# A change to a kernel

A Trainium2 kernel in Tile. Each change is traced through the code before it is run; then its result is given, and at the end why.

## The inputs

From the reference program:

~~~python
D_MODEL = 2048
BATCH = 1
SEQ = 256
DEPTH = 1
HEAD_DIM = 64
N_HEADS_SWA = 16
N_KV_SWA = 2
N_HEADS_FOX = 16
WINDOW = 128
BLOCK = 128
D_FF = 5632
CONV_WIDTH = 3
EPS = 1e-6
D_SWA = N_HEADS_SWA * HEAD_DIM
D_KV_SWA = N_KV_SWA * HEAD_DIM
D_FOX = N_HEADS_FOX * HEAD_DIM
D_MIX = D_SWA + D_FOX
D_IN = D_SWA + 2 * D_KV_SWA + 3 * D_FOX + N_HEADS_FOX
kernel_name = "hymba_swa_sink_fox_alibi_convffn"
_drawn_inputs = setup_inputs
def setup_inputs(seed: int = 0) -> dict:
    key = jax.random.key(seed)
    ks = jax.random.split(key, 17)
    f32 = jnp.float32
    nrm = lambda k, shape, s: jax.random.normal(k, shape, f32) * s
    gain = lambda k, n: 1.0 + 0.05 * jax.random.normal(k, (DEPTH, n), f32)
    return {
        "x": jax.random.normal(ks[0], (BATCH, SEQ, D_MODEL), f32),
        "pre_mix_g": gain(ks[1], D_MODEL),
        "w_in": nrm(ks[2], (DEPTH, D_MODEL, D_IN), D_MODEL ** -0.5),
        "b_forget": 2.0 + 0.5 * jax.random.normal(ks[3], (DEPTH, N_HEADS_FOX), f32),
        "sinks": nrm(ks[4], (DEPTH, N_HEADS_SWA), 1.0),
        "grp_swa_g": gain(ks[5], D_SWA),
        "grp_fox_g": gain(ks[6], D_FOX),
        "w_out": nrm(ks[7], (DEPTH, D_MIX, D_MODEL), D_MIX ** -0.5),
        "post_mix_g": gain(ks[8], D_MODEL),
        "pre_ffn_g": gain(ks[9], D_MODEL),
        "w_up": nrm(ks[10], (DEPTH, D_MODEL, 2 * D_FF), D_MODEL ** -0.5),
        "conv_w": nrm(ks[11], (DEPTH, CONV_WIDTH, 2 * D_FF), CONV_WIDTH ** -0.5),
        "conv_b": nrm(ks[12], (DEPTH, 2 * D_FF), 0.02),
        "w_down": nrm(ks[13], (DEPTH, D_FF, D_MODEL), D_FF ** -0.5),
        "post_ffn_g": gain(ks[14], D_MODEL),
    }
def setup_inputs(seed=0):
    import zlib
    import numpy as np
    out = dict(_drawn_inputs(seed))
    spreads = {}
    factors = {'conv_b': 3.541}
    for name, (base, spread) in spreads.items():
        noise = np.random.default_rng([zlib.crc32(name.encode()), seed]).standard_normal(out[name].shape)
        drawn = base * np.exp(spread * noise) if base else spread * noise
        out[name] = __import__('jax').numpy.asarray(drawn.astype(out[name].dtype))
    for name, factor in factors.items():
        out[name] = (out[name] * factor).astype(out[name].dtype)
    return out
~~~

## The kernel

This version passes the check below. Parts that the changes do not touch are left out, as marked.

~~~python
from contextlib import ExitStack
import concourse.bass as bass
import concourse.tile as tile
from concourse import mybir
from concourse._compat import with_exitstack
from concourse.masks import make_identity
F32 = mybir.dt.float32
F32R = mybir.dt.float32r
BF16 = mybir.dt.bfloat16
AF = mybir.ActivationFunctionType
ALU = mybir.AluOpType
AX = mybir.AxisListType
PSUM = bass.MemoryType.PSUM
DRAM = bass.MemoryType.DRAM
P = 128
S = 256
D = 2048
DFF = 5632
H = 16
KT = D // P
EPS = 1e-6
NEG = -1e30
FHALF = 22
HOLD = 6
SEVENS = (((0, 0, 1, 1, 2, 2), (0,) * 11), ((0, 0, 1, 1, 2), (0, 1, 2)))
STORED = ((0, 2, 10), (0, 0, 1), (0, 0, 3), (0, 0, 5), (1, 0, 1), (1, 0, 3), (1, 2, 0), (1, 2, 1), (1, 2, 2))
SUMS = (0, 768, 1536, 2304, None, 3328)
LOW = (14, 4, 4, 4)
ROOM = 112
@with_exitstack
def hybrid_layer(ctx: ExitStack, tc: tile.TileContext, x, pre_mix_g, w_in, b_forget, sinks,
# ... lines 32 to 35 left out
    xf, of = x[0], out[0]
    w_in, w_out, w_up, w_down = w_in[0], w_out[0], w_up[0], w_down[0]
    conv_w = conv_w[0]
    const = ctx.enter_context(tc.tile_pool(name="const", bufs=1))
    main = ctx.enter_context(tc.tile_pool(name="main", bufs=1))
    wp = ctx.enter_context(tc.tile_pool(name="wp", bufs=4))
    small = ctx.enter_context(tc.tile_pool(name="small", bufs=4))
    ps = ctx.enter_context(tc.tile_pool(name="ps", bufs=1, space=PSUM))
    small.tile([P, ROOM], F32, tag="room", bufs=1, name="room")
    ctx.enter_context(tc.manual_schedule(engines={mybir.EngineType.PE}))
    def bank(tag="acc"):
        return ps.tile([P, 512], F32, tag=tag, bufs=4, name="bank_" + tag)
    now, todo = [0], {}
    def tick():
        now[0] += 1
        for f in todo.pop(now[0], []):
            f()
    def later(n, f):
        todo.setdefault(now[0] + n, []).append(f)
    UNIT = 1024
    WB = 5
    loaded_last = [None]
    def w_load(src, a, c, pin=False, raw=None, after=False):
        if raw is None:
            raw = wp.tile([P, UNIT], F32, tag="raw", bufs=5, name="raw")
        i = sp.dma_start(raw[:, :a * c].rearrange("p (a c) -> p a c", a=a), src)
        before, loaded_last[0] = loaded_last[0], i
        if after:
            behind(i, before)
        if pin:
            tc.keep_in_program_order(i)
        return raw, a, c
    unit, period = [0], [2]
    def w_parts(n, keep=None, held=True):
        if keep and keep[0] is None:
            return keep[1]
        if keep:
            hi, lo = [keep[0].tile([P, UNIT], F32R, tag="h" + x, bufs=keep[1], name="w" + x)
                      for x in ("hi", "lo")]
            return hi[:, :n], lo[:, :n]
        pair = wp.tile([P, 2 * UNIT + 128], F32R, tag="pair", bufs=WB, name="wpair")
# ... lines 77 to 79 left out
        hi, lo = held or (0, 0)
        return pair[:, hi:hi + n], pair[:, UNIT + lo:UNIT + lo + n]
    def w_high(unit, keep=None, held=True):
        raw, a, c = unit
        n = a * c
        hi, lo = w_parts(n, keep, held)
        act.copy(hi, raw[:, :n])
        def low():
            dve.tensor_tensor(lo, raw[:, :n], hi.bitcast(F32), op=ALU.subtract)
        return [x.rearrange("p (a c) -> p a c", a=a) for x in (hi, lo)], low
    def w_split(unit, pin=False, keep=None, begun=None, between=None,
                held=True):
        raw, a, c = unit
        n = a * c
        hi, lo = begun or w_parts(n, keep, held)
# ... lines 95 to 106 left out
    def w_unit(src, a, c, keep=None):
        return w_split(w_load(src, a, c), keep=keep, held=False)
    def w_rows(w, k0, a, c0, c):
        return w[k0 * P:(k0 + a) * P, c0:c0 + c].rearrange("(a p) c -> p a c", p=P)
    ident = const.tile([P, P], F32, tag="ident", name="ident")
    make_identity(nc, ident)
    ones = const.tile([P, P], F32, tag="ones", name="ones")
    pool.memset(ones, 1.0)
    mhalf = const.tile([P, 16], F32, tag="mhalf", name="mhalf")[:, 0:1]
    pool.memset(mhalf, -0.5)
    gpre = const.tile([16, P], F32, tag="gpre", name="gpre")
    act.dma_start(gpre, pre_mix_g.rearrange("o (a p) -> (o a) p", p=P))
    const.tile([P, 112], F32, tag="room", name="room")
    x_in = main.tile([P, 2, D], F32, tag="x", name="x_in")
    xv = xf.rearrange("(t p) c -> p t c", p=P)
    first = [[], []]
    head = wp.tile([P, UNIT], F32, tag="raw", bufs=5, name="raw")
    for i in range(2):
        cs = slice(i * 256, (i + 1) * 256)
# ... lines 126 to 131 left out
    def first_load(c):
        cs = slice(c * 512, (c + 1) * 512)
        tc.keep_in_program_order(sp.dma_start(x_in[:, :, cs], xv[:, :, cs]))
        for i, c0 in enumerate((1024, 0)):
            first[i].append(w_load(w_rows(w_in, c * 4, 4, c0, 256), 4, 256, True))
    first_load(1)
    junk = main.tile([P, 512], BF16, tag="junk", bufs=1, name="junk")
    dve.memset(junk, 0.0)
    warm = bank()
    def warm_up(n):
        for i in range(n):
            pe.matmul(warm, junk[:, 0:P], junk, start=True, stop=True)
    warm_up(6)
    gcol = const.tile([P, 48], F32, tag="gcol", name="gcol")
# ... lines 146 to 148 left out
    def rstd_of(ssq, n, out_tag):
        v = small.tile([P, 1], F32, tag="rv", name="rv")
        dve.tensor_scalar(v, ssq, 1.0 / n, EPS, op0=ALU.mult, op1=ALU.add)
        r = small.tile([P, 1], F32, tag=out_tag, bufs=2, name=out_tag)
        pool.tensor_tensor(r, v, mhalf, op=ALU.pow)
        return r
    hT = main.tile([P, KT, 512], F32R, tag="hT", name="hT")
    def to_T(srcs, t0, n, g0, pin=False):
        for part in range(2):
            for kt, tb in srcs:
                hi = hT[:, kt, t0:t0 + n]
                gk = gcol[:, g0 + kt:g0 + kt + 1]
                if part == 0:
                    i = act.activation(hi, tb, AF.Copy, scale=gk)
                else:
                    i = dve.scalar_tensor_tensor(hT[:, kt, 256 + t0:256 + t0 + n], tb, gk,
                                                 hi.bitcast(F32), op0=ALU.mult, op1=ALU.subtract)
                if pin:
                    tc.keep_in_program_order(i)
    def diag_of(r):
        dg = small.tile([P, P], F32, tag="diag", bufs=2, name="diag")
        dve.tensor_scalar(dg, ident, r, None, op0=ALU.mult)
        return dg
    def row_of(dgs, bk):
        for t, dg in enumerate(dgs):
            pe.matmul(bk[:, t * P:(t + 1) * P], ones, dg, start=True, stop=True)
        return bk[:, 0:256]
    def unit_T(parts, u, banks, ticks=True, halves=False):
        hi, lo = parts
        def high(a):
            kt = u * 4 + a
            for m, b in enumerate(banks):
                pe.matmul(b, hi[:, a, m * P:(m + 1) * P], hT[:, kt, 0:512], start=(kt == 0),
                          stop=(kt == KT - 1))
        def low(a):
            for m, b in enumerate(banks):
                pe.matmul(b[:, 256:512], lo[:, a, m * P:(m + 1) * P],
                          hT[:, u * 4 + a, 0:256], start=False, stop=False)
# ... lines 187 to 202 left out
        def get(u):
            if u not in parts:
                parts[u] = w_split(w_load(w_rows(w, u * 4, 4, c0, 256), 4, 256))
            return parts[u]
        def high(u):
            hi = get(u)[0]
            for a in range(4):
                kt = u * 4 + a
                for m, b in enumerate(banks):
                    pe.matmul(b, hi[:, a, m * P:(m + 1) * P], hT[:, kt, 0:512], start=(kt == 0),
                              stop=(last == (0, kt)))
        def low(u):
            lo = get(u)[1]
            for a in range(4):
                for m, b in enumerate(banks):
                    pe.matmul(b[:, 256:512], lo[:, a, m * P:(m + 1) * P],
                              hT[:, u * 4 + a, 0:256], start=False,
                              stop=(last == (1, u * 4 + a)))
# ... lines 221 to 224 left out
    LONG = ((0, 1), (0, 1, 2, 3), (2, 3))
# ... lines 226 to 228 left out
        def get(u):
            if u not in parts:
                parts[u] = w_split(w_load(w_rows(w, u * 4, 4, c0, 256), 4, 256),
                                   held=(16, 80 if parts or runs[0] else 120))
            return parts[u]
# ... lines 234 to 247 left out
    LATE = ((), (0,), (0, 1), (1, 2, 3), (2, 3))
    def both(x, n):
        return x.unsqueeze(1).to_broadcast([P, 2, n])
    def mm3(b, lhs, t, hi, lo, cols, first, last):
        h, l = lhs[:, t * P:(t + 1) * P], lhs[:, 256 + t * P:256 + (t + 1) * P]
        for i, (a, r) in enumerate(((h, hi), (h, lo), (l, hi))):
            pe.matmul(b, a, r[:, cols], start=(first and i == 0), stop=(last and i == 2))
    def behind(made, first):
        tc.add_manual_dep(
            made.ins, first.ins.name,
            mybir.DependencyInfo(mybir.DependencyClass.NoSync, mybir.DependencyReason.DATA),
            reason="order")
    def split(hi, lo, src):
        high = act.copy(hi, src)
        dve.tensor_tensor(lo, src, hi.bitcast(F32), op=ALU.subtract)
        return high
    with tc.tile_pool(name="mixp", bufs=1) as mp:
        oT = [mp.tile([P, 512], F32R, tag="oT", bufs=16, name=f"oT{j}") for j in range(16)]
        sqs = mp.tile([P, 2, S], F32, tag="sqs", name="sqs")
        att = tc.tile_pool(name="att", bufs=1)
        ap = att.__enter__()
        rpre, dpre = [], []
        sqx = [small.tile([P, 4], F32, tag=f"sqx{t}", bufs=1, name=f"sqx{t}") for t in range(2)]
        def x_part(c, k2s, tag="att"):
            srcs = []
            for k2 in k2s:
                for j in range(2):
                    if tag == "acc" or j == 0:
                        tb = bank(tag)
                    kt = c * 4 + k2 * 2 + j
                    for t in range(2):
                        pe.transpose(tb[:, j * 256 + t * P:j * 256 + (t + 1) * P],
                                     x_in[:, t, kt * P:(kt + 1) * P], ident)
                    srcs.append((kt, tb[:, j * 256:(j + 1) * 256]))
            to_T(srcs, 0, 256, 0, True)
        squares = [(c, t) for c in range(4) for t in range(2)]
        def x_square(n):
            for _ in range(n):
                c, t = squares.pop(0)
                tc.keep_in_program_order(
                    act.activation(junk, x_in[:, t, c * 512:(c + 1) * 512], AF.Square,
                                   accum_out=sqx[t][:, c:c + 1]))
        scr = main.tile([P, 2 * D], F32, tag="y", name="scr")
        rowk, rowq, dist, u0, u1 = (scr[:, i * 256:(i + 1) * 256] for i in range(5))
        rot = [0]
        def scratch():
            rot[0] += 1
            i = 6 + rot[0] % 10
            return scr[:, i * 256:(i + 1) * 256]
        def rows_pre():
            rb = row_of(dpre, bank("att"))
            dve.tensor_copy(rowk, rb)
            act.activation(rowq, rb, AF.Copy, scale=0.125)
        begun = w_parts(UNIT)
        tc.keep_in_program_order(dve.tensor_copy(begun[0][:, 0:512], head[:, 0:512]))
# ... lines 303 to 306 left out
        for u in range(4):
            if u:
                parts = w_split(first[0][u], True)
            else:
                parts = w_split(first[0][u], True, begun=begun,
                                between=lambda: x_part(0, (1,), "acc"))
            if u < 2:
                first_load(u + 2)
            unit_T(parts, u, bkv, False, u == 0)
            if u:
                x_square((2, 3, 2)[u - 1])
            parts = w_split(first[1][u], True)
            if u == 0:
                x_square(1)
            if u < 3:
                x_part(u + 1, (0, 1))
            else:
                for t in range(2):
                    st = small.tile([P, 1], F32, tag="st", name="st")
# ... lines 326 to 330 left out
        gst = const.tile([32, P], F32, tag="gpre", name="gst")
# ... lines 332 to 334 left out
        bfb = const.tile([P, H], F32, tag="bfb", name="bfb")
        sp.dma_start(bfb, b_forget[0].partition_broadcast(P))
        snk = const.tile([P, H], F32, tag="snk", name="snk")
        sp.dma_start(snk, sinks[0].partition_broadcast(P))
        nsnk = const.tile([P, H], F32, tag="nsnk", name="nsnk")
        pool.tensor_scalar(nsnk, snk, -1.0, None, op0=ALU.mult)
        def gains():
            gb2 = bank("att")
            pe.transpose(gb2[:, :32], gst, ident[:32, :32])
            dve.tensor_copy(gcol[:, 16:48], gb2[:, :32])
        later(9, gains)
        pool.iota(dist, pattern=[[-1, 256]], base=P, channel_multiplier=1,
                  allow_small_or_imprecise_dtypes=True)
        pool.affine_select(out=dist, in_=dist, compare_op=ALU.is_ge, fill=-NEG, base=P,
                           pattern=[[-1, 256]], channel_multiplier=1)
        pool.affine_select(out=dist, in_=dist, compare_op=ALU.is_ge, fill=-NEG, base=-1,
                           pattern=[[1, 256]], channel_multiplier=-1)
        for u, base in ((u0, 0), (u1, -P)):
            pool.memset(u, 1.0)
            pool.affine_select(out=u, in_=u, compare_op=ALU.is_ge, fill=0.0, base=base,
                               pattern=[[1, 256]], channel_multiplier=-1)
        vpa = ap.tile([P, 2, 2, P], F32R, tag="vpa", name="vpa")
        vpb = main.tile([P, 2, 2, 8, P], F32R, tag="x", name="vpb")
        NK = 3
        keys = ap.tile([P, 2 * NK, S], F32R, tag="keys", name="keys")
        khi, klo = ([keys[:, i + n, :] for i in range(NK)] for n in (0, NK))
        halves = slice(0, 64), slice(64, 128)
        c_dram = tc.dram_tile([H, S], F32, name="c_dram")
        def evac_sum(b, dst, row):
            c = scratch()
            act.copy(c, b[:, 256:512])
            dve.tensor_tensor(dst, b[:, 0:256], c, op=ALU.add)
            pool.tensor_tensor(dst, dst, row, op=ALU.mult)
        def q_pair(b):
            q = scratch()
            evac_sum(b, q, rowq)
            qh = ap.tile([P, 256], F32R, tag="qh", bufs=6, name="qh")
            ql = ap.tile([P, 256], F32R, tag="ql", bufs=6, name="ql")
            split(qh, ql, q)
            return qh, ql
        def k_pair(b, i):
            k = scratch()
            evac_sum(b, k, rowk)
            split(khi[i], klo[i], k)
        tiles = (1, slice(0, 256)), (0, slice(256, 384))
        def attend(j, q, ki, values, table, h0, sink, at):
            qh, ql = q
            kh, kl = khi[ki], klo[ki]
            st = {}
            def scores():
                p = st["p"]
                sb = [bank("att") for _ in range(2)]
                passes = ((qh, kh), (ql, kh), (qh, kl))
                for cs, t, nk in ((slice(0, 256), 1, 256), (slice(256, 384), 0, P)):
                    for n, (a, b) in enumerate(passes):
                        for e, r in enumerate(halves):
                            pe.matmul(sb[e][:, cs], a[r, t * P:(t + 1) * P], b[r, 0:nk],
                                      start=(n == 0), stop=(n == 2))
                nm = small.tile([P, 2, 2], F32, tag="nm", name="nm")
                for t, cs in tiles:
                    for e in range(2):
                        dve.tensor_tensor_reduce(
                            p[:, e, cs], sb[e][:, cs], p[:, e, cs], -1.0,
                            nsnk[:, h0 + e:h0 + e + 1] if sink else -NEG,
                            ALU.add, ALU.min, nm[:, t, e:e + 1])
                rs = small.tile([P, 2, 2], F32, tag="rs", name="rs")
                if sink:
                    es = small.tile([P, 2, 2], F32, tag="es", name="es")
# ... lines 403 to 405 left out
                for t, cs in tiles:
                    for e in range(2):
                        act.activation(p[:, e, cs], p[:, e, cs], AF.Exp, bias=nm[:, t, e:e + 1],
                                       scale=-1.0, accum_out=rs[:, t, e:e + 1])
                if sink:
                    dve.tensor_tensor(rs, rs, es, op=ALU.add)
                dve.reciprocal(rs, rs)
                for t, cs in tiles:
                    for e in range(2):
                        dve.tensor_scalar(p[:, e, cs], p[:, e, cs], rs[:, t, e:e + 1], None,
                                          op0=ALU.mult)
            def transposes():
                p = st["p"]
                st["h"] = ap.tile([P, 2, 384], F32R, tag="ph", name="ph")
                st["l"] = ap.tile([P, 2, 384], F32R, tag="pl", name="pl")
                for e in range(2):
                    pb = bank("att")
                    for i, c in enumerate((256, 0, P)):
                        pe.transpose(pb[:, i * P:(i + 1) * P], p[:, e, c:c + P], ident)
                    split(st["h"][:, e, :], st["l"][:, e, :], pb[:, :384])
            def pv():
                ph, pl = st["h"], st["l"]
                o = bank("att")
                ov = o.rearrange("p (e q) -> p e q", e=2)
                passes = ((0, ph), (0, pl)) if sink else ((0, ph), (1, ph), (0, pl))
                for n, (hl, p) in enumerate(passes):
                    pe.matmul(ov, values(hl, 0), p[:, :, 0:256], start=(n == 0), stop=False)
                for n, (hl, p) in enumerate(passes):
                    pe.matmul(ov[:, :, P:256], values(hl, 1), p[:, :, 256:384], start=False,
                              stop=(n == len(passes) - 1))
                sq = ap.tile([P, 256], F32, tag="sqo", bufs=1, name="sqo")
                if sink:
                    half = ap.tile([64, 512], F32, tag="half", bufs=1, name="half")
                    act.copy(half, o[64:128, :])
                    ob = scratch()
                    for e in range(2):
                        cs = slice(e * 256, (e + 1) * 256)
                        dve.tensor_tensor(ob[e * 64:(e + 1) * 64, :], o[0:64, cs], half[:, cs],
                                          op=ALU.add)
                    g = gcol[:, 32 + j:33 + j]
                    hi, lo = oT[j][:, 0:256], oT[j][:, 256:512]
                    act.activation(hi, ob, AF.Copy, scale=g)
                    act.activation(sq, ob, AF.Square)
                    dve.scalar_tensor_tensor(lo, ob, g, hi.bitcast(F32), op0=ALU.mult,
                                             op1=ALU.subtract)
                for e in () if sink else range(2):
                    r = slice(e * 64, (e + 1) * 64)
                    g = gcol[r, 32 + j:33 + j]
                    hi, lo = oT[j][r, 0:256], oT[j][r, 256:512]
                    act.activation(hi, ov[r, e, :], AF.Copy, scale=g)
                    act.activation(sq[r, :], ov[r, e, :], AF.Square)
                    dve.scalar_tensor_tensor(lo, ov[r, e, :], g, hi.bitcast(F32), op0=ALU.mult,
                                             op1=ALU.subtract)
                acc = sqs[:, j // 8, :]
                if j % 8 == 0:
                    pool.tensor_copy(acc, sq)
                else:
                    pool.tensor_tensor(acc, acc, sq, op=ALU.add)
            def tables():
                st["p"] = ap.tile([P, 2, 384], F32, tag="p", bufs=2, name="p")
                table(st["p"])
            for n, f in zip((max(at[0] - 3, 1),) + at, (tables, scores, transposes, pv)):
                later(n, f)
        def swa_pair(p, q, at):
            def table(t):
                for e in range(2):
                    slope = 2.0 ** (-8.0 * (2 * p + e + 1) / H)
                    pool.tensor_scalar(t[:, e, 0:256], dist, -slope, None, op0=ALU.mult)
                    pool.tensor_scalar(t[:, e, 256:384], dist[:, P:256], -slope, None,
                                       op0=ALU.mult)
            attend(p, q, p // 4, lambda hl, t: vpa[:, t, p // 4, :], table, 2 * p, True, at)
        cq = ap.tile([P, 2, H], F32, tag="cq", name="cq")
        def fox_pair(p, q, ki, at):
            def table(t):
                cb = ap.tile([P, 2, 256], F32, tag="cb", bufs=2, name="cb")
                sp.dma_start(cb.rearrange("p e k -> p (e k)"),
                             c_dram[2 * p:2 * p + 2, :].rearrange("e k -> (e k)")
                             .partition_broadcast(P))
                for e in range(2):
                    h = 2 * p + e
                    pool.tensor_scalar(t[:, e, 0:256], cb[:, e, :], -1.0, cq[:, 1, h:h + 1],
                                       op0=ALU.mult, op1=ALU.add)
                    pool.tensor_scalar(t[:, e, 256:384], cb[:, e, 0:P], -1.0, cq[:, 0, h:h + 1],
                                       op0=ALU.mult, op1=ALU.add)
                v = t[:, :, P:384]
                pool.affine_select(out=v, in_=v, compare_op=ALU.is_ge, fill=NEG, base=0,
                                   pattern=[[0, 4], [-1, P]], channel_multiplier=1)
            attend(8 + p, q, ki, lambda hl, t: vpb[:, hl, t, p, :], table, 2 * p, False, at)
        def stages(n, m):
            return n, n + 4 + 4 * m, n + 8 + 4 * m
        def kv_a():
            k32 = scratch()
            evac_sum(bkv[0], k32, rowk)
            ksw = scratch()
            sp.dma_start(ksw[64:128, :], k32[0:64, :])
            sp.dma_start(ksw[0:64, :], k32[64:128, :])
            for i, (e_src, o_src) in enumerate(((k32, ksw), (ksw, k32))):
                for r, src in zip(halves, (e_src, o_src)):
                    split(khi[i][r, :], klo[i][r, :], src[r, :])
            v32 = scratch()
            evac_sum(bkv[1], v32, rowk)
            def v_T():
                vb = bank("att")
                for t in range(2):
                    pe.transpose(vb[:, t * P:(t + 1) * P], v32[:, t * P:(t + 1) * P], ident)
                vv = vb[:, :256].rearrange("p (t k d) -> p t k d", t=2, k=2)
                split(vpa[:, :, :, 0:64], vpa[:, :, :, 64:128], vv)
            later(3, v_T)
        kv_a()
# ... lines 515 to 522 left out
        z = ap.tile([P, 2, H], F32, tag="z", name="z")
        for p0, npair, cols in ((0, 3, 384), (3, 3, 384), (6, 2, 272)):
            b2 = [bank(), bank()]
            c0 = 3328 + p0 * P
            per = 3 if cols == 272 else 2
            for k0 in range(0, KT, per):
                na = min(per, KT - k0)
                hi, lo = w_unit(w_rows(w_in, k0, na, c0, cols), na, cols)
                for a in range(na):
                    kt = k0 + a
                    for t, b in enumerate(b2):
                        mm3(b[:, :cols], hT[:, kt, 0:512], t, hi[:, a, :], lo[:, a, :],
                            slice(0, cols), kt == 0, kt == KT - 1)
                    if kt % 4 != 0:
                        tick()
            for t, b in enumerate(b2):
                bv = b[:, :npair * P].rearrange("p (j c) -> p j c", c=P)
                vh, vl = vpb[:, 0, t, p0:p0 + npair, :], vpb[:, 1, t, p0:p0 + npair, :]
                act.activation(vh, bv, AF.Copy, scale=rpre[t])
                dve.scalar_tensor_tensor(vl, bv, rpre[t], vh.bitcast(F32), op0=ALU.mult,
                                         op1=ALU.subtract)
                if cols == 272:
                    dve.scalar_tensor_tensor(z[:, t, :], b[:, 256:272], rpre[t], bfb,
                                             op0=ALU.mult, op1=ALU.add)
        az = ap.tile([P, 2, H], F32, tag="az", name="az")
        act.activation(az, z, AF.Abs)
        act.activation(az, az, AF.Exp, scale=-1.0)
        act.activation(az, az, AF.Ln, bias=1.0)
        lf = ap.tile([P, 2, H], F32, tag="lf", name="lf")
        dve.scalar_tensor_tensor(lf, z, 0.0, az, op0=ALU.min, op1=ALU.subtract)
        def cumsum():
            cb0 = bank("att")
            pe.matmul(cb0[:H, 0:256], lf[:, 0, :], u0, start=True, stop=False)
            pe.matmul(cb0[:H, 0:256], lf[:, 1, :], u1, start=False, stop=True)
            cT = scr[0:H, 1280:1536]
            dve.tensor_copy(cT, cb0[:H, 0:256])
            sp.dma_start(c_dram, cT)
            cb1 = bank("att")
            pe.matmul(cb1[:, 0:H], u0[:, 0:P], lf[:, 0, :], start=True, stop=True)
            pe.matmul(cb1[:, H:2 * H], u0[:, P:256], lf[:, 0, :], start=True, stop=False)
            pe.matmul(cb1[:, H:2 * H], u1[:, P:256], lf[:, 1, :], start=False, stop=True)
            dve.tensor_copy(cq, cb1[:, 0:2 * H].rearrange("p (t h) -> p t h", t=2))
        later(7, cumsum)
        def group_rstd(i, into):
            gbk = bank("att")
            for t in range(2):
                pe.matmul(gbk[:, t:t + 1], sqs[:, i, t * P:(t + 1) * P], ones[:, 0:1],
                          start=True, stop=True)
            for t in range(2):
                into.append(rstd_of(gbk[:, t:t + 1], 1024, f"rg{i}{t}"))
        rstd_a, rstd_b = [], []
        later(18, lambda: group_rstd(0, rstd_a))
        for g in range(4):
            bq = [bank(), bank()]
# ... lines 577 to 580 left out
            for m in range(2):
                ki = (2 * g + m + 2) % NK
                k_pair(bk[m], ki)
                fox_pair(2 * g + m, qs[m], ki, stages(5, m))
        later(stages(5, 1)[2] + 5, lambda: group_rstd(1, rstd_b))
        mix_sb = main.tile([P, 2, D], F32, tag="y", name="mix_sb")
        mix = [[mix_sb[:, t, n * 512:(n + 1) * 512] for n in range(4)] for t in range(2)]
        def out_half(half, evac, chunks):
            for n in chunks:
                b2 = [bank(), bank()]
                for u in range(4):
                    hi, lo = w_unit(w_rows(w_out, half * 8 + u * 2, 2, n * 512, 512), 2, 512)
                    for a in range(2):
                        k = u * 2 + a
                        for t in range(2):
                            mm3(b2[t], oT[half * 8 + k], t, hi[:, a, :], lo[:, a, :],
                                slice(0, 512), k == 0, k == 7)
                        tick()
                for t, b in enumerate(b2):
                    evac(t, n, b)
        def evac_a(t, n, b):
            act.activation(mix[t][n], b, AF.Copy, scale=rstd_a[t])
        out_half(0, evac_a, range(4))
        att.__exit__(None, None, None)
        hold = tc.tile_pool(name="hold", bufs=1)
        hp = hold.__enter__()
        gbc = hp.tile([P, D], F32, tag="gbc", name="gbc_mix")
        sp.dma_start(gbc, post_mix_g[0].partition_broadcast(P))
        x_sb = main.tile([P, 2, D], F32, tag="x", name="x_sb")
        for t in range(2):
            sp.dma_start(x_sb[:, t, :], xf[t * P:(t + 1) * P, :])
        msq = [small.tile([P, 5], F32, tag=f"msq{t}", bufs=1, name=f"msq{t}") for t in range(2)]
        def evac_b(t, n, b, h=None):
            i, cs = (n, slice(0, 512)) if h is None else (4 if h else n,
                                                          slice(h * 256, h * 256 + 256))
            m = mix[t][n][:, cs]
            dve.scalar_tensor_tensor(m, b[:, cs], rstd_b[t], m, op0=ALU.mult, op1=ALU.add)
            act.activation(junk[:, cs], m, AF.Square, accum_out=msq[t][:, i:i + 1])
            pool.tensor_tensor(m, m, gbc[:, n * 512:(n + 1) * 512][:, cs], op=ALU.mult)
        out_half(1, evac_b, range(2))
        hT2 = main.tile([P, KT, 512], F32R, tag="hT", name="hT2")
        hT = hT2
        dffn, rmix = [], []
        sq2 = [small.tile([P, 4], F32, tag=f"sqm{t}", bufs=1, name=f"sqm{t}") for t in range(2)]
        def mix_rstd(t):
            st = small.tile([P, 1], F32, tag="st", name="st_m")
            dve.tensor_reduce(st, msq[t][:, 0:4 + t], axis=AX.X, op=ALU.add)
            rmix.append(rstd_of(st, D, f"rmix{t}"))
        def residual(t, n):
            xs = x_sb[:, t, n * 512:(n + 1) * 512]
            dve.scalar_tensor_tensor(xs, mix[t][n], rmix[t], xs, op0=ALU.mult, op1=ALU.add)
        def turn(t, n):
            tb = bank("att")
            for j in range(4):
                c = n * 512 + j * P
                pe.transpose(tb[:, j * P:(j + 1) * P], x_sb[:, t, c:c + P], ident)
            kts = [(n * 4 + j, tb[:, j * P:(j + 1) * P]) for j in range(4)]
            def high():
                for kt, b in kts:
                    act.activation(hT[:, kt, t * P:(t + 1) * P], b, AF.Copy,
                                   scale=gcol[:, 16 + kt:17 + kt])
            def low(some=slice(0, 4)):
                for kt, b in kts[some]:
                    dve.scalar_tensor_tensor(hT[:, kt, 256 + t * P:256 + (t + 1) * P], b,
                                             gcol[:, 16 + kt:17 + kt],
                                             hT[:, kt, t * P:(t + 1) * P].bitcast(F32),
                                             op0=ALU.mult, op1=ALU.subtract)
            return high, low
        def x_squares(t):
            for n in range(4):
                act.activation(junk, x_sb[:, t, n * 512:(n + 1) * 512], AF.Square,
                               accum_out=sq2[t][:, n:n + 1])
        def out_cols(n, t, cs):
            b = bank()
            for k, hi, lo in kept[n]:
                mm3(b[:, cs], oT[8 + k], t, hi, lo, cs, k == 0, k == 7)
            return b
# ... lines 658 to 675 left out
        def gate_unit(u):
            (hi, lo), low = w_high(w_load(w_rows(w_up, u * 4, 4, 0, 256), 4, 256))
            gate.extend((hi[:, i, :], lo[:, i, :]) for i in range(4))
            return low
# ... lines 680 to 707 left out
    with tc.tile_pool(name="ffn", bufs=1) as fp:
        cst = fp.tile([P, 512], F32, tag="s", name="cst")[0:88, :].rearrange("p (k c) -> p k c", k=4)
# ... lines 710 to 712 left out
        cw = fp.tile([P, 4, 88], F32, tag="cw", name="cw")
        rowf = fp.tile([P, 256], F32, tag="rowf", name="rowf")
        def ffn_tables():
            for t in range(2):
                st2 = small.tile([P, 1], F32, tag="st", name="st_x")
                dve.tensor_reduce(st2, sq2[t], axis=AX.X, op=ALU.add)
                dffn.append(diag_of(rstd_of(st2, D, f"rffn{t}")))
            def rows():
                cbk = bank("att")
                for k in range(4):
                    pe.transpose(cbk[:, k * 88:(k + 1) * 88], cst[:, k, :], ident[:88, :88])
                dve.tensor_copy(cw.rearrange("p k c -> p (k c)"), cbk[:, :352])
                dve.tensor_copy(rowf, row_of(dffn, bank("att")))
            return rows
        NU = 2
        ubuf = [fp.tile([P, 2, 258], F32, tag=f"u{i}", name=f"u{i}") for i in range(NU)]
        for u in ubuf:
            pool.memset(u[:, :, 0:2], 0.0)
        fp.tile([P, 16], F32, tag="gap", name="gap")
        cnt = [0]
        x_dram = tc.dram_tile([2 * P, D], F32, name="x_dram")
        def rows_of(b):
            u = ubuf[cnt[0] % NU]
            cnt[0] += 1
            if type(b) is list:
                for m, x in enumerate(b):
                    c = fp.tile([P, 256], F32, tag="cs", bufs=1, name="cs")
# ... lines 740 to 746 left out
        def conv(u, ch, y):
            act.activation(y, u[:, 2:258], AF.Identity, bias=cw[:, 3, ch:ch + 1],
                           scale=cw[:, 2, ch:ch + 1])
            dve.scalar_tensor_tensor(y, u[:, 1:257], cw[:, 1, ch:ch + 1], y, op0=ALU.mult,
                                     op1=ALU.add)
            dve.scalar_tensor_tensor(y, u[:, 0:256], cw[:, 0, ch:ch + 1], y, op0=ALU.mult,
                                     op1=ALU.add)
            return y
# ... lines 755 to 762 left out
                def load(j=j, b=b):
                    b.append(room())
                    for a in range(2):
                        tc.keep_in_program_order(
                            sp.dma_start(b[0][:, 2 * a:2 * a + 2, :], src[:, a, :, j]))
                def add(b=b):
                    x = b[0]
                    for y, p, q in ((x[:, 0:2], x[:, 0:2], x[:, 1:4:2]),
                                    (x[:, 3], x[:, 3], x[:, 0]), (x[:, 2], x[:, 2], x[:, 3])):
                        tc.keep_in_program_order(dve.tensor_tensor(y, p, q, op=ALU.add))
                def store(j=j, b=b):
                    tc.keep_in_program_order(sp.dma_start(t[:, :, j], b[0]))
# ... lines 775 to 779 left out
            def v(x, t):
                return x.rearrange("p (h t c) -> p h t c", h=2, t=2)[:, :, t, :]
            def each(kts):
                for kt in kts:
                    for m, b in enumerate(banks):
                        yield kt, b, slice(m * P, (m + 1) * P)
            def gate_high(t, *kts):
                for kt, b, ms in each(range(*kts)):
                    pe.matmul(v(b, t), gate[kt][0][:, ms], v(hT[:, kt, 0:512], t),
                              start=(t == 0 and kt == 0), stop=False)
            def gate_low(u):
                for kt, b, ms in each(range(u * 4, u * 4 + 4)):
                    pe.matmul(b[:, 256:512], gate[kt][1][:, ms], hT[:, kt, 0:256],
                              start=False, stop=(kt == KT - 1))
# ... lines 794 to 809 left out
        ysq = [small.tile([P, 5], F32, tag=f"ysq{t}", bufs=1, name=f"ysq{t}") for t in range(2)]
        gbf = None
        def g_tile(j):
            return fp.tile([P, 512], F32R, tag="G", bufs=FHALF, name=f"G{j}")[:, 0:512]
        G = [[g_tile(j) for j in range(FHALF)], []]
# ... lines 815 to 817 left out
        def sums_at(half, u):
            at, w = SUMS[min(u, 5)], 384 if u < least[half] or u > 5 else 512
            if not sums:
                sums.extend([main.tile([P, 4096], F32R, tag="x", name="sums"),
                             fp.tile([P, UNIT], F32R, tag="gb1", name="more")])
            if u == FHALF // 2 - 1:
                x, w = sums[2], 512
            else:
                x = sums[1][:, 0:2 * w] if at is None else sums[0][:, at:at + 2 * w]
            return w, x[:, :w], x[:, w:]
        def parts_of(half, k, t):
            return G[half][k][:, t * P:(t + 1) * P], G[half][k][:, 256 + t * P:256 + (t + 1) * P]
        def sums_of(half, u):
            w, hi, lo = sums_at(half, u)
            x = [(hi[:, i:i + P], lo[:, i:i + P]) for i in range(0, w, P)]
            return x if w == 512 else x + [parts_of(half, u * 2, 1)]
        kept_sums = {}
        def late_sums(u):
            v = kept_sums[u]
            if u == FHALF // 2 - 1:
                sums.append(fp.tile([P, UNIT], F32R, tag="gb2", name="late"))
                pool.dma_start(sums[2], v)
                return
            w, hi, lo = sums_at(0, u)
            x = sums[0][:, SUMS[5]:SUMS[5] + 2 * w].rearrange("p (h c) -> p h c", h=2)
            z = G[0][u * 2].rearrange("p (h t c) -> p h t c", h=2, t=2)[:, :, 1, :]
            v = v.rearrange("p (h c) -> p h c", h=2)
            pool.dma_start(x, v[:, :, 0:w])
            pool.dma_start(z, v[:, :, w:512])
        gains, downs, LAST = [], [], FHALF // 2 - HOLD
        def down(half, t, n, b, gain=None):
            ys = y_sb[:, t, n * 512:(n + 1) * 512]
            downs.append(dve.tensor_tensor(ys, b, ys, op=ALU.add))
            if half:
                act.activation(junk, ys, AF.Square, scale=D ** -0.5,
                               accum_out=ysq[t][:, n:n + 1])
                (gain or pool.tensor_tensor)(
                    ys, ys, gbf[n // 2][:, n % 2 * 512:(n % 2 + 1) * 512], op=ALU.mult)
        def products(b, held, hi, lo, opened, closes=False):
            for i, (x, r) in enumerate(((held[0], hi), (held[0], lo), (held[1], hi))):
                pe.matmul(b, x, r, start=b not in opened and not i,
                          stop=closes and i == 2)
            opened.append(b)
        latest = [None]
        def split_into(dst, src, n):
            hi, lo = (x[:, :n * 512] for x in dst)
            latest[0] = split(hi, lo, src[:, :n * 512])
            return [(hi[:, i:i + 512], lo[:, i:i + 512]) for i in range(0, n * 512, 512)]
        def add(top, low, first=None):
            b11, b12, b21, b22 = (x[:, i:i + 512] for x in (top, low) for i in (0, 512))
            for y, p, q in ((b11, b11, b12), (b12, b12, b22), (b22, b22, b11), (b21, b21, b22)):
                made = dve.tensor_tensor(y, p, q, op=ALU.add)
                if first and y is b11:
                    behind(made, first)
        def room_of(early, tag, bufs, name):
            if early:
                return early.pop(0)
            return tag and fp.tile([P, UNIT], F32, tag=tag, bufs=bufs, name=name)
# ... lines 876 to 909 left out
        def four(half, n, u, pair, opened):
            hi, lo = w_unit(w_rows(w_down, half * FHALF + u * 2, 2, n * 512, 512), 2, 512)
            for i in range(2):
                for t in range(2):
                    products(pair[t], parts_of(half, u * 2 + i, t), hi[:, i, :], lo[:, i, :], opened,
                             u == FHALF // 2 - 1 and i == 1)
        def fold(half, n, a, c, d, f):
# ... lines 917 to 924 left out
            else:
                s = fp.tile([P, 512], F32, tag="s", name="s")
# ... lines 927 to 935 left out
        def gated(us, c0, yy):
            gates = []
            for m, u in enumerate(us):
                gates.append(conv(u, c0 // P + m, yy[:, m, :]))
            return gates
        def gelu(gates):
            for y in gates:
                act.activation(y, y, AF.Gelu_apprx_tanh)
        def valued(us, c0, yy, gates):
            ys = [conv(u, 44 + c0 // P + m, yy[:, 2 + m, :]) for m, u in enumerate(us)]
            for y, x in zip(ys, gates):
                dve.tensor_tensor(y, y, x, op=ALU.mult)
            return ys
        def sums_of_y(half, g, ys):
            s = fp.tile([P, 512], F32, tag="s", name="s")
            (a11, a21), (a12, a22) = [(y[:, 0:P], y[:, P:256]) for y in ys]
            s2, s3, s4, s1 = (s[:, i * P:i * P + P] for i in range(4))
            if g < least[half]:
                s1 = a21
            pool.tensor_tensor(s3, a11, a21, op=ALU.subtract)
            pool.tensor_tensor(s1, a21, a22, op=ALU.subtract)
            pool.tensor_tensor(s2, s1, a11, op=ALU.subtract)
            pool.tensor_tensor(s4, a12, s2, op=ALU.add)
            return s
        def split_G(half, g, m, y):
            gt = G[half][g * 2 + m]
            split(gt[:, 0:256], gt[:, 256:512], y)
        def split_sums(half, g, s):
            w, *parts = sums_at(half, g)
            split(*parts, s[:, :w])
        def keep_sums(g, s):
            x = fp.tile([P, UNIT], F32R, tag="gb2", name="late")
            high = split(x[:, 0:512], x[:, 512:1024], s)
            if latest[0]:
                behind(high, latest[0])
            kept_sums[g] = tc.dram_tile([P, UNIT], F32R, name="s_dram")
            pool.dma_start(kept_sums[g], x)
        def joined():
# ... lines 974 to 991 left out
            def load():
                if wanted:
                    loaded.append(w_load(*wanted.pop(0)))
            def unit(held=False):
                x = w_split(loaded.pop(0), held=held)
                load()
                return x
            def held_unit(u):
                return unit((16, 80 if u else 120))
            def rows(u):
                return [w_load(w_rows(w_down, u * 2 + i, 1, 1024, 1024), 1, 1024,
                               raw=fp.tile([P, UNIT], F32, tag=f"gb{2 - 2 * i}", name=x),
                               after=not u and not i)[0]
                        for i, x in enumerate(("top", "low"))]
            def begin(u, w11, w21, w22):
                products(a, parts_of(0, u * 2, 0), *w11, opened, u == final)
                products(b, parts_of(0, u * 2 + 1, 0), *w21, opened, u == final)
                products(e, sums_of(0, u)[2], *w22, opened, u == final)
            def end(u, t1, t3, t4, t2):
                s2, s3, s4, s1 = sums_of(0, u)
                products(d, s1, *t1, opened, u == final)
                products(f, s3, *t3, opened, u == final)
                products(c, s2, *t2, opened, u == final)
                products(g7, parts_of(0, u * 2 + 1, 1), *t4, opened, u == final)
            def two(x, n):
                hi, lo = (v.rearrange("p a c -> p (a c)") for v in x)
                return [(hi[:, i:i + 512], lo[:, i:i + 512]) for i in range(0, n * 512, 512)]
# ... lines 1019 to 1025 left out
            for g in range(steps + 1):
# ... lines 1027 to 1067 left out
                yy = fp.tile([P, 4, 256], F32, tag="yy", bufs=2, name="yy")
# ... lines 1069 to 1091 left out
        for half in range(2):
# ... lines 1093 to 1096 left out
            for g in range(0 if half else FHALF // 2):
# ... lines 1098 to 1107 left out
                yy = fp.tile([P, 4, 256], F32, tag="yy", bufs=2, name="yy")
# ... lines 1109 to 1124 left out
                if not g:
                    four_of = main.tile([P, 4, 4, 256], F32, tag="y", name="staged")
# ... lines 1127 to 1131 left out
            if half == 1:
                rest = main.tile([P, KT, 512], F32R, tag="hT", name="rest")
# ... lines 1134 to 1136 left out
            if not half:
                four_of = main.tile([P, 4, UNIT], F32, tag="y", name="early")
                early = [four_of[:, i] for i in range(4)]
            for n in (0, 2) if half else (0,):
# ... lines 1141 to 1146 left out
                for i in range(FHALF // 2 - len(at)):
# ... lines 1148 to 1158 left out
                    if not half and i == 0:
                        early.clear()
                        y_sb = main.tile([P, 2, D], F32, tag="y", name="y_sb")
# ... lines 1162 to 1165 left out
                    if i == max((0, *at)):
                        if gains:
                            past = small.tile([P, 1], F32, tag="ry", bufs=2, name="past")
# ... lines 1169 to 1179 left out
                if half and not tail:
                    gbf = [fp.tile([P, UNIT], F32, tag=f"gb{i}", name=f"gbc_ffn{i}")
# ... lines 1182 to 1191 left out
        def before_last(t, n):
            st = small.tile([P, 1], F32, tag="st", name="st_y")
            dve.tensor_reduce(st, ysq[t][:, 0:n], axis=AX.X, op=ALU.add)
            v = small.tile([P, 1], F32, tag="rv", name="rv")
            dve.tensor_scalar(v, st, EPS, None, op0=ALU.add)
            return v
        def rstd_y(t, n, v):
            v2 = small.tile([P, 1], F32, tag="rv", name="rv")
            dve.tensor_tensor(v2, ysq[t][:, n:n + 1], v, op=ALU.add)
            r = small.tile([P, 1], F32, tag="ry", bufs=2, name="ry")
            pool.tensor_tensor(r, v2, mhalf, op=ALU.pow)
            return r
        def square(t, i, b, cs):
            act.activation(junk[:, cs], b[:, cs], AF.Square, scale=D ** -0.5,
                           accum_out=ysq[t][:, i:i + 1])
        def gained(ys, b, cs):
            dve.tensor_tensor(ys, b[:, cs], gbf[1][:, 512:][:, cs], op=ALU.mult)
        def finish(t, cs, r, q, y=None):
            dve.scalar_tensor_tensor(y_sb[:, t, cs], y_sb[:, t, cs] if y is None else y, r,
                                     x_sb[:, t, cs], op0=ALU.mult, op1=ALU.add)
            q.dma_start(of[t * P:(t + 1) * P, cs], y_sb[:, t, cs])
        held = []
# ... lines 1214 to 1227 left out
        x_sb = main.tile([P, 2, D], F32, tag="x", name="x_end")
# ... lines 1229 to 1240 left out
        last = fp.tile([P, 256], F32, tag="cs", bufs=1, name="last")
# ... lines 1242 to 1259 left out
_INS = ['x', 'pre_mix_g', 'w_in', 'b_forget', 'sinks', 'grp_swa_g', 'grp_fox_g', 'w_out',
        'post_mix_g', 'pre_ffn_g', 'w_up', 'conv_w', 'conv_b', 'w_down', 'post_ffn_g']
_OUTS = [((1, 256, 2048), 'float32')]
def kernel(**inputs):
# ... lines 1264 to 1270 left out
    for name in _INS:
        a = _np.ascontiguousarray(inputs[name])
        arrays[f"in_{name}_dram"] = a
        args.append(nc.dram_tensor(f"in_{name}_dram", a.shape, _mybir.dt.from_np(a.dtype), kind="ExternalInput").ap())
    for i, (shape, dtype) in enumerate(_OUTS):
        dt = _mybir.dt.from_np(_np.dtype(dtype))
        args.append(nc.dram_tensor(f"out_{i}_dram", shape, dt, kind="ExternalOutput").ap())
# ... lines 1278 to 1283 left out
~~~

## The check

Each version is built for the chip and then run in the instruction-level simulator with its race detector on. The run must end, and the outputs must be finite and agree with the reference within bounds. A version can fail by a data race, a semaphore race, a deadlock, NaN or inf, wrong values, a read of memory that it has not written, or a refusal by the build. The simulator fills memory that was never written with NaN and refuses most reads of bytes that still belong to an earlier tile. Tile gives a tile its slot at its first write; tiles of one tag take their slots in the order in which the code first writes them, while other ready work may be reordered; a deadlock over slots is found when the kernel is built. The race detector takes semaphore waits and drains, with what follows from them, as order. Queue order serves between TensorE's matmuls and transposes, except in the row-tile case below; on another engine it does not order a compute instruction's write after an earlier compute instruction's read, whatever the distance. It also counts as data races, when nothing orders them, two engines on one PSUM bank and 32-partition quadrant, reads included; two matmuls from different row tiles of one tiling mode into one bank and quadrant; and two Pool instructions in which different Q7 cores both read or both write the same 16 partitions, the cores being counted from each operand's start partition. A wait on an engine's compute instruction covers its earlier compute instructions. Most reads of SBUF or PSUM bytes last written under another tensor's name are refused, padding included.

## Change 1, to the kernel above

~~~diff
--- before.py
+++ after.py
@@ -354,7 +354,7 @@
             pool.affine_select(out=u, in_=u, compare_op=ALU.is_ge, fill=0.0, base=base,
                                pattern=[[1, 256]], channel_multiplier=-1)
         vpa = ap.tile([P, 2, 2, P], F32R, tag="vpa", name="vpa")
-        vpb = main.tile([P, 2, 2, 8, P], F32R, tag="x", name="vpb")
+        vpb = main.tile([P, 2, H, P], F32R, tag="x", name="vpb")
         NK = 3
         keys = ap.tile([P, 2 * NK, S], F32R, tag="keys", name="keys")
         khi, klo = ([keys[:, i + n, :] for i in range(NK)] for n in (0, NK))
@@ -427,35 +427,24 @@
                 ph, pl = st["h"], st["l"]
                 o = bank("att")
                 ov = o.rearrange("p (e q) -> p e q", e=2)
-                passes = ((0, ph), (0, pl)) if sink else ((0, ph), (1, ph), (0, pl))
-                for n, (hl, p) in enumerate(passes):
-                    pe.matmul(ov, values(hl, 0), p[:, :, 0:256], start=(n == 0), stop=False)
-                for n, (hl, p) in enumerate(passes):
-                    pe.matmul(ov[:, :, P:256], values(hl, 1), p[:, :, 256:384], start=False,
-                              stop=(n == len(passes) - 1))
+                for e, to in ((slice(0, 2), ov),) if sink else ((0, ov[:, 0]), (1, ov[:, 1])):
+                    for n, (t, x) in enumerate(((0, ph), (0, pl), (1, ph), (1, pl))):
+                        pe.matmul(to[..., P * t:256], values(e, t),
+                                  x[:, e, 256 * t:256 + P * t], start=(n == 0), stop=(n == 3))
                 sq = ap.tile([P, 256], F32, tag="sqo", bufs=1, name="sqo")
-                if sink:
-                    half = ap.tile([64, 512], F32, tag="half", bufs=1, name="half")
-                    act.copy(half, o[64:128, :])
-                    ob = scratch()
-                    for e in range(2):
-                        cs = slice(e * 256, (e + 1) * 256)
-                        dve.tensor_tensor(ob[e * 64:(e + 1) * 64, :], o[0:64, cs], half[:, cs],
-                                          op=ALU.add)
-                    g = gcol[:, 32 + j:33 + j]
-                    hi, lo = oT[j][:, 0:256], oT[j][:, 256:512]
-                    act.activation(hi, ob, AF.Copy, scale=g)
-                    act.activation(sq, ob, AF.Square)
-                    dve.scalar_tensor_tensor(lo, ob, g, hi.bitcast(F32), op0=ALU.mult,
-                                             op1=ALU.subtract)
-                for e in () if sink else range(2):
-                    r = slice(e * 64, (e + 1) * 64)
-                    g = gcol[r, 32 + j:33 + j]
-                    hi, lo = oT[j][r, 0:256], oT[j][r, 256:512]
-                    act.activation(hi, ov[r, e, :], AF.Copy, scale=g)
-                    act.activation(sq[r, :], ov[r, e, :], AF.Square)
-                    dve.scalar_tensor_tensor(lo, ov[r, e, :], g, hi.bitcast(F32), op0=ALU.mult,
-                                             op1=ALU.subtract)
+                half = ap.tile([64, 512], F32, tag="half", bufs=1, name="half")
+                act.copy(half, o[64:128, :])
+                ob = scratch()
+                for e in range(2):
+                    cs = slice(e * 256, (e + 1) * 256)
+                    dve.tensor_tensor(ob[e * 64:(e + 1) * 64, :], o[0:64, cs], half[:, cs],
+                                      op=ALU.add)
+                g = gcol[:, 32 + j:33 + j]
+                hi, lo = oT[j][:, 0:256], oT[j][:, 256:512]
+                act.activation(hi, ob, AF.Copy, scale=g)
+                act.activation(sq, ob, AF.Square)
+                dve.scalar_tensor_tensor(lo, ob, g, hi.bitcast(F32), op0=ALU.mult,
+                                         op1=ALU.subtract)
                 acc = sqs[:, j // 8, :]
                 if j % 8 == 0:
                     pool.tensor_copy(acc, sq)
@@ -473,7 +462,7 @@
                     pool.tensor_scalar(t[:, e, 0:256], dist, -slope, None, op0=ALU.mult)
                     pool.tensor_scalar(t[:, e, 256:384], dist[:, P:256], -slope, None,
                                        op0=ALU.mult)
-            attend(p, q, p // 4, lambda hl, t: vpa[:, t, p // 4, :], table, 2 * p, True, at)
+            attend(p, q, p // 4, lambda e, t: vpa[:, t, p // 4, :], table, 2 * p, True, at)
         cq = ap.tile([P, 2, H], F32, tag="cq", name="cq")
         def fox_pair(p, q, ki, at):
             def table(t):
@@ -490,7 +479,7 @@
                 v = t[:, :, P:384]
                 pool.affine_select(out=v, in_=v, compare_op=ALU.is_ge, fill=NEG, base=0,
                                    pattern=[[0, 4], [-1, P]], channel_multiplier=1)
-            attend(8 + p, q, ki, lambda hl, t: vpb[:, hl, t, p, :], table, 2 * p, False, at)
+            attend(8 + p, q, ki, lambda e, t: vpb[:, t, 2 * p + e, :], table, 2 * p, False, at)
         def stages(n, m):
             return n, n + 4 + 4 * m, n + 8 + 4 * m
         def kv_a():
@@ -536,8 +525,9 @@
                     if kt % 4 != 0:
                         tick()
             for t, b in enumerate(b2):
-                bv = b[:, :npair * P].rearrange("p (j c) -> p j c", c=P)
-                vh, vl = vpb[:, 0, t, p0:p0 + npair, :], vpb[:, 1, t, p0:p0 + npair, :]
+                bv = b[:, :npair * P].rearrange("p (h c) -> p h c", c=64)
+                heads = slice(2 * p0, 2 * (p0 + npair))
+                vh, vl = vpb[:, t, heads, 0:64], vpb[:, t, heads, 64:128]
                 act.activation(vh, bv, AF.Copy, scale=rpre[t])
                 dve.scalar_tensor_tensor(vl, bv, rpre[t], vh.bitcast(F32), op0=ALU.mult,
                                          op1=ALU.subtract)
~~~

### Trace

1. The hunks in order.
   - Hunk 1 changes `vpb` from `[P, 2, 2, 8, P]` to `[P, 2, H, P]`, F32R, pool `main`, tag `x`.
   - Hunk 2a changes the PV matmuls in `pv`: four passes, once with both heads for sink pairs and once per head for fox pairs. They write one `att` bank.
   - Hunk 2b makes the evacuation for sink pairs (`half`, `scratch()`, `ob`, full-height `oT` writes) serve fox pairs also. The tags are `half`, `sqo` and `oT`, and the tile is `scr` (pool `main`, tag `y`).
   - Hunks 3 and 4 change the lambdas: `vpa[:, t, p // 4, :]` and `vpb[:, t, 2 * p + e, :]`.
   - Hunk 5 changes the writes of `vpb`: per-head hi in columns 0:64, lo in 64:128.

2. Size and shape of `vpb`. The old free size is 2*2*8*128 = 4096 elements, and the new one is 2*16*128 = 4096. There is no growth. `bv` has shape [128, 2*npair, 64]. For p0=0, `heads` is 0:6 (six heads, 384 columns). For p0=3 it is 6:12. For p0=6 with npair=2 it is 12:16, with 256 of the 272 columns. Together the three trips write heads 0..15 for t=0 and t=1, hi and lo. The read `vpb[:, t, 2 * p + e, :]` reaches at most 2*7+1 = 15. Every byte that is read has a writer under the name `vpb`.

3. Do the head columns agree? The old layout put head 2p in columns 0:64 of pair p and head 2p+1 in 64:128. Splitting the same columns by c=64 gives index 2p+e. The stationary operand for one head is now [128 keys, hi 64 | lo 64], so the output has hi products on partitions 0:64 and lo products on 64:128. Adding the halves gives the head's output, as is already done for `vpa`. The values are consistent.

4. The matmul ranges. `transposes` fills `ph` with query tile 0 / key block 0 at 0:128, query tile 1 / key block 0 at 128:256, and query tile 1 / key block 1 at 256:384. With t=0 the slices are `to[..., 0:256]` and `x[:, e, 0:256]`. With t=1 they are `to[..., 128:256]` and `x[:, e, 256:384]`. The widths are 256 and 128 per head on both sides, and key block t meets `values(e, t)`. For sink pairs e is `slice(0, 2)`, which gives [128, 2, 256] and [128, 2, 128]. These match.

5. Does the second `start` in the fox bank spoil the first head? For e=0 four matmuls run to stop on columns 0:256. Then e=1 starts on columns 256:512 of the same bank. The Trainium skill's PSUM page states that `first_mm` clears the has_written bits of the whole 2 KiB bank but leaves the data. Head 0 receives no later accumulation, so its sums remain. Head 1 overwrites 256:512 first and then adds to those bits. All 512 columns on all 128 partitions are written before `act.copy(half, o[64:128, :])` reads them.

6. The evacuation. `half` is [64, 512] and is written completely. `dve.tensor_tensor` reads `o[0:64, cs]` from PSUM and `half` from SBUF, so only one tensor input is in PSUM. `ob` is written on partitions 0:64 for head 0 and 64:128 for head 1, which is the arrangement that `oT[8 + p]` had before. `gcol[:, 32 + j]` supplies both heads' gains. `sq` is filled on all partitions. The arithmetic holds.

7. Rotation of `scratch()`. The slots are 6..15, ten of them. `ob` is consumed before another `scratch()` call, within the same `pv`. `q`, `k` and their `c` are also consumed at once. `cT` is at columns 1280:1536, slot 5, outside the rotation. No live value is overwritten by the extra calls.

8. How long does `scr` now live? `scr = main.tile([P, 2 * D], F32, tag="y", ...)` comes from a pool with bufs=1. The next tile of the tag is `mix_sb = main.tile([P, 2, D], F32, tag="y", ...)`, whose first write is in `evac_a`. Before the change, the last fox-phase use of `scr` was in `q_pair` and `k_pair`, inside `for g in range(4)` and ahead of `out_half(0, ...)`. The fox branch of `pv` read PSUM directly. Now each fox `pv` writes and reads `scr`. When do the last ones fire?

9. Call the tick count at the end of g=3 T. `fox_pair(2 * g + m, ..., stages(5, m))` with g=3 registers:
   - pair 6 (m=0): scores T+5, transposes T+9, pv T+13;
   - pair 7 (m=1): scores T+5, transposes T+13, pv T+17.

   No printed tick lies between these calls and `out_half(0, evac_a, range(4))`. That function ticks once per k, eight times per chunk: n=0 covers T+1..T+8, n=1 covers T+9..T+16, n=2 covers T+17..T+24. The `evac_a` calls for n=0 come after tick T+8 and make the first write to `mix_sb`. Pair 6's `pv` fires in chunk 1, and pair 7's in chunk 2 after that chunk's k=0 matmuls. So `scr` is accessed after `mix_sb` is first written in code order.

10. Could Tile delay `evac_a` on ACT until both `pv` calls are done? The slot of tag `y` is released only after every accessor of `scr`, pair 7's `ob` included. ACT may be reordered, but TensorE is under `manual_schedule(engines={mybir.EngineType.PE})`, so its instructions keep code order. The `acc` banks have bufs=4. Chunk 0 takes two and chunk 1 takes two. Chunk 2 needs two more, and its first matmul needs a bank that chunk 0 or chunk 1 returns. Chunk 0's banks are read only by `evac_a` for n=0, and chunk 1's by `evac_a` for n=1. Both write `mix_sb`.

11. The cycle in full:
    - chunk 2's k=0 matmul waits for an `acc` bank;
    - the bank waits for an `evac_a`;
    - `evac_a` waits for the `y` slot;
    - the slot waits for the last access of `scr`, pair 7's `ob`;
    - `ob` needs pair 7's PV matmuls, which sit on TensorE behind chunk 2's k=0 matmul.

    Pair 6 alone (tick T+13, chunk 1) would not close the cycle, since chunk 1 has banks of its own. Pair 7 at T+17 does. No other order of ACT, VectorE or Pool work removes it.

12. Other places. `half` and `sqo` are allocated in `ap`, and pair 7's `pv` is issued before `att.__exit__`, which comes after tick T+32. The `p` and `cb` tags are untouched. Whether `to[...]` with an ellipsis is accepted by an access pattern is not shown by any line; its meaning is otherwise plain.

13. The weighing. The layout and the numbers of the new PV path hold, and the PSUM group order is safe. The lifetime of `scr` overlaps that of its successor in a one-slot tag, and the in-order TensorE stream together with four `acc` banks makes that a closed wait on every schedule. The forecast is a deadlock over slots, found while the kernel is built. The remaining doubt is small and concerns the ellipsis and left-out lines.

Verdict before the run: it deadlocks (chance of passing: 4 in 100).

### Result

The version deadlocked.

~~~text
DeadlockException: Deadlock detected!
Tile x_sb_3410 (needed by I-3411, InstDMACopy from kernel.py::601) is waiting for a slot of tag 'x' of pool 'main' (bufs=1); all of that tag's slots are held by vpb_434.
Tile mix_sb_2944 (needed by I-3111, InstActivation from kernel.py::592) is waiting for a slot of tag 'y' of pool 'main' (bufs=1); all of that tag's slots are held by scr_137.
Tile bank_acc_3231 (needed by I-3238, InstMatmult from kernel.py::254) is waiting for a slot of tag 'acc' of pool 'ps' (bufs=4); all of that tag's slots are held by bank_acc_2945, bank_acc_2946, bank_acc_3113, bank_acc_3114.
Tile wpair_3353 (needed by I-3354, InstTensorCopy from kernel.py::100) is waiting for a slot of tag 'pair' of pool 'wp' (bufs=5); all of that tag's slots are held by wpair_3235, wpair_3270, wpair_3287, wpair_3315, wpair_3336.
Tile raw_3451 (needed by I-3452, InstDMACopy from kernel.py::61) is waiting for a slot of tag 'raw' (without tag= or offset=, a tile's tag is its name) of pool 'wp' (bufs=5); all of that tag's slots are held by raw_3351, raw_3368, raw_3385, raw_3417, raw_3434.
If the tiles on a line above must be live at the same time, raise bufs= for their tag or give some of them another tag.
  line 1268, in kernel: with _tile.TileContext(nc) as tc:
~~~

## Trying a fix

Step 11 found it: `mix_sb_2944` waits for tag `y`, held by `scr_137`; `bank_acc_3231` waits for `acc`; pair 7's pending `pv` keeps `vpb_434` too. The repair must take `ob` out of `scr`; `half` has the needed bytes reserved, unlike any new tile.

~~~diff
--- before.py
+++ after.py
@@ -433,10 +433,10 @@
                                   x[:, e, 256 * t:256 + P * t], start=(n == 0), stop=(n == 3))
                 sq = ap.tile([P, 256], F32, tag="sqo", bufs=1, name="sqo")
-                half = ap.tile([64, 512], F32, tag="half", bufs=1, name="half")
-                act.copy(half, o[64:128, :])
-                ob = scratch()
+                half = ap.tile([P, 512], F32, tag="half", bufs=1, name="half")
+                act.copy(half[0:64, :], o[64:128, :])
+                ob = half[:, 0:256]
                 for e in range(2):
                     cs = slice(e * 256, (e + 1) * 256)
-                    dve.tensor_tensor(ob[e * 64:(e + 1) * 64, :], o[0:64, cs], half[:, cs],
+                    dve.tensor_tensor(ob[e * 64:(e + 1) * 64, :], o[0:64, cs], half[0:64, cs],
                                       op=ALU.add)
                 g = gcol[:, 32 + j:33 + j]
~~~

No `pv` touches `scr` any more, so `mix_sb` can take the slot before pair 7 finishes. `half` keeps 2 KiB per partition. Head 0 adds exactly in place; head 1 reads columns 256:512 and writes partitions 64:128, so no needed operand is lost. Fewer `scratch()` calls only lengthen the life of rotated values. The remaining risk is a numerical or race fault in the new PV path, hidden until now by the build failure. Chance of passing: 90 in 100.

The patched version passed the check.

The run confirms the cure: the build ends and the outputs agree, in the simulator only, since the patched version was not run on a chip. The new PV layout stays. Given up is an overlap: the next pair's copy into `half` also waits for the last reads of `ob`. "The repair must take `ob` out of `scr`" is too strong: `mix_sb` under another tag would also break the cycle, if it had room.

## Why change 1 failed

The deciding rule comes from the code and the message: a slot frees only after all accessors of its tile, slices included. A later tile of a one-slot tag therefore must not be needed by work that stands in front of the earlier tile's last use on an engine kept in code order.

Before the change the fox branch of `pv` read `ov` directly and used no `scr`, so `mix_sb` could take the slot whatever the fox pairs still had to do. The patch restores that freedom.

On a chip. The build stops while the instructions are being ordered, so no program exists and nothing reaches a chip.

The trace in hindsight. Steps 8 to 11 decided it, and their counts hold when recounted. The doubt in step 12 about the ellipsis in `to[...]` is settled by the patched version, which keeps it and builds; its pass also supports the layout and group order of steps 2 to 6 in the simulator. Step 9 counts from the end of the g=3 projections, so the left-out projection lines do not affect the count.

To carry over. When deferred work starts to use a slice of a long-lived tile in a one-slot tag, count the ticks to its last firing and compare them with the first write of the tag's next tile. If that work comes later, follow what the waiting writes hold back, here the banks, to any engine that keeps code order, and see whether the deferred work stands behind it there.
